# A change to a kernel

A Trainium2 kernel in Tile. Each change is traced through the code before it is run; then its result is given, and at the end why.

## The inputs

From the reference program:

~~~python
D_MODEL = 1024
BATCH = 1
SEQ = 512
DEPTH = 2
GRID_W = 64
CTX_LEN = 256
N_MIXERS = 2
GQA_HEADS = 16
GQA_KV_HEADS = 4
GQA_GROUP = GQA_HEADS // GQA_KV_HEADS
GQA_HEAD_DIM = D_MODEL // GQA_HEADS
MLA_HEADS = 16
MLA_Q_RANK = (3 * D_MODEL) // 8
MLA_KV_RANK = D_MODEL // 4
MLA_NOPE_DIM = 64
MLA_ROPE_DIM = 32
MLA_V_DIM = 64
FFN_HIDDEN = 4 * D_MODEL
ROPE_THETA = 10000.0
Q_BLOCK = 128
NORM_EPS = 1e-6
DEEPNORM_ALPHA = (2.0 * DEPTH) ** 0.25
DEEPNORM_BETA = (8.0 * DEPTH) ** -0.25
kernel_name = "hybrid_gqa_mla_deepnorm_dit"
_drawn_inputs = setup_inputs
def setup_inputs(seed: int = 0) -> dict:
    key = jax.random.key(seed)
    ks = jax.random.split(key, 20)
    d = D_MODEL
    n_a = (DEPTH + N_MIXERS - 1) // N_MIXERS
    n_b = DEPTH // N_MIXERS
    def w(k, shape, fan_in, gain=1.0):
        return jax.random.normal(k, shape, jnp.float32) * (gain * fan_in ** -0.5)
    def gain_vec(k, shape):
        return 1.0 + 0.02 * jax.random.normal(k, shape, jnp.float32)
    qkv_cols = (GQA_HEADS + 2 * GQA_KV_HEADS) * GQA_HEAD_DIM
    mla_in_cols = MLA_Q_RANK + MLA_KV_RANK + MLA_ROPE_DIM
    return {
        "x": jax.random.normal(ks[0], (BATCH, SEQ, d), jnp.float32),
        "c": jax.random.normal(ks[1], (BATCH, d), jnp.float32),
        "ctx": jax.random.normal(ks[2], (BATCH, CTX_LEN, d), jnp.float32),
        "c_ctx": jax.random.normal(ks[3], (d,), jnp.float32),
        "w_ada": w(ks[4], (DEPTH, d, 6 * d), d),
        "b_ada": 0.02 * jax.random.normal(ks[5], (DEPTH, 6 * d), jnp.float32),
        "ln_g": gain_vec(ks[6], (DEPTH, 2, d)),
        "ln_b": 0.02 * jax.random.normal(ks[7], (DEPTH, 2, d), jnp.float32),
        "mlp_w1": w(ks[8], (DEPTH, d, FFN_HIDDEN), d),
        "mlp_w2": w(ks[9], (DEPTH, FFN_HIDDEN, d), FFN_HIDDEN, DEEPNORM_BETA),
        "gqa_w_qkv": w(ks[10], (n_a, d, qkv_cols), d),
        "gqa_q_norm": gain_vec(ks[11], (n_a, GQA_HEAD_DIM)),
        "gqa_k_norm": gain_vec(ks[12], (n_a, GQA_HEAD_DIM)),
        "gqa_w_o": w(ks[13], (n_a, GQA_HEADS * GQA_HEAD_DIM, d), GQA_HEADS * GQA_HEAD_DIM, DEEPNORM_BETA),
        "mla_w_in": w(ks[14], (n_b, d, mla_in_cols), d),
        "mla_q_norm": gain_vec(ks[15], (n_b, MLA_Q_RANK)),
        "mla_kv_norm": gain_vec(ks[16], (n_b, MLA_KV_RANK)),
        "mla_w_uq": w(ks[17], (n_b, MLA_Q_RANK, MLA_HEADS * (MLA_NOPE_DIM + MLA_ROPE_DIM)), MLA_Q_RANK),
        "mla_w_ukv": w(ks[18], (n_b, MLA_KV_RANK, MLA_HEADS * (MLA_NOPE_DIM + MLA_V_DIM)), MLA_KV_RANK),
        "mla_w_o": w(ks[19], (n_b, MLA_HEADS * MLA_V_DIM, d), MLA_HEADS * MLA_V_DIM, DEEPNORM_BETA),
    }
def setup_inputs(seed=0):
    import zlib
    import numpy as np
    out = dict(_drawn_inputs(seed))
    spreads = {}
    factors = {'ctx': 4.716, 'gqa_q_norm': 8.0, 'gqa_k_norm': 8.0, 'mla_q_norm': 8.0, 'mla_kv_norm': 8.0}
    for name, (base, spread) in spreads.items():
        noise = np.random.default_rng([zlib.crc32(name.encode()), seed]).standard_normal(out[name].shape)
        drawn = base * np.exp(spread * noise) if base else spread * noise
        out[name] = __import__('jax').numpy.asarray(drawn.astype(out[name].dtype))
    for name, factor in factors.items():
        out[name] = (out[name] * factor).astype(out[name].dtype)
    return out
~~~

## The kernel

This version passes the check below. Parts that the changes do not touch are left out, as marked.

~~~python
import math
from contextlib import ExitStack
import numpy as np
import concourse.bass as bass
import concourse.tile as tile
from concourse import mybir
from concourse.masks import make_identity
from concourse._compat import with_exitstack
F32 = mybir.dt.float32
F32R = mybir.dt.float32r
AF = mybir.ActivationFunctionType
ALU = mybir.AluOpType
AX = mybir.AxisListType
PSUM = bass.MemoryType.PSUM
DRAM = bass.MemoryType.DRAM
P = 128
D = 1024
SEQ = 512
CTX = 256
NTOK = SEQ + CTX
NLT = SEQ // P
NCT = CTX // P
NT = NTOK // P
KD = D // P
HID = 4096
NH = HID // P
GRID_W = 64
THETA = 10000.0
EPS = 1e-6
ALPHA = 4.0 ** 0.25
G = 2
R = 2
@with_exitstack
def backbone(ctx, tc, a, out):
    nc = tc.nc
    def pool(stack, name, bufs=1, side="left", space=None):
        kw = {"space": space} if space is not None else {"side": side}
        return stack.enter_context(tc.tile_pool(name=name, bufs=bufs, reuse_waits="tile", **kw))
    const = pool(ctx, "const")
    wpool = pool(ctx, "wpool")
    dram = pool(ctx, "dram", space=DRAM)
    ps = pool(ctx, "ps", space=PSUM)
    def big():
        return ps.tile([P, 2, 512], F32, name="big", tag="big", bufs=2)
    def one():
        return ps.tile([P, 512], F32, name="one", tag="one", bufs=4)
    def split_hi(dst, src):
        return nc.scalar.copy(out=dst, in_=src)
    def split_lo(dst, src, hi):
        return nc.vector.tensor_tensor(out=dst, in0=src, in1=hi.bitcast(F32), op=ALU.subtract)
    def raw_tile(src, n):
        raw = wpool.tile([P, 1024], F32, name="raw", tag="raw", bufs=3)
        nc.sync.dma_start(raw[:, 0:n], src)
        return raw
    def weight(src, n=1024, wp=None, tiles=None, gate=None):
        raw = raw_tile(src, n)
        if gate is not None:
            nc.gpsimd.tensor_tensor(out=raw, in0=raw, in1=gate, op=ALU.mult)
        if tiles is not None:
            wh, wl = tiles
        elif wp is None:
            wh = wpool.tile([P, 1024], F32R, name="wh", tag="wh", bufs=6)
            wl = wpool.tile([P, 1024], F32R, name="wl", tag="wl", bufs=6)
        else:
            wh = wp.tile([P, 1024], F32R, name="wxh", tag="wxh", bufs=2)
            wl = wp.tile([P, 1024], F32R, name="wxl", tag="wxl", bufs=2)
        split_hi(wh[:, 0:n], raw[:, 0:n])
        split_lo(wl[:, 0:n], raw[:, 0:n], wh[:, 0:n])
        return wh, wl
    def mm3(o, lh, ll, rh, rl, start, stop):
        nc.tensor.matmul(o, lh, rh, start=start, stop=False)
        nc.tensor.matmul(o, lh, rl, start=False, stop=False)
        nc.tensor.matmul(o, ll, rh, start=False, stop=stop)
    cT = const.tile([P, KD, 2], F32, name="cT")
    nc.sync.dma_start(cT, a["cT"])
    ident = const.tile([P, P], F32, name="ident")
    make_identity(nc, ident)
    nhalf = const.tile([P, 8], F32, name="nhalf")
    nc.gpsimd.memset(nhalf, -0.5)
    scT = const.tile([P, KD, 32], F32, name="scT")
    nc.vector.memset(scT, 0.0)
    esc = const.tile([P, KD, 2], F32, name="esc")
# ... lines 83 to 86 left out
    gates = dram.tile([4, 2, D], F32, name="gates")
    modT = {}
    onehot = const.tile([P, 33], F32, name="onehot")
    nc.vector.memset(onehot, 0.0)
    nc.vector.memset(onehot[:, 1:2], 1.0)
    brows = [const.tile([P, 256], F32, name=f"brow{i}") for i in range(2)]
    for b in brows:
        nc.gpsimd.memset(b, 0.0)
    halves = [brows[0][:, 0:P], brows[0][:, P : 2 * P]]
    def ada_bias(src, n, queue=nc.sync):
        ring = halves if n == P else brows
        ring.append(ring.pop(0))
        b = ring[-1]
        for g in range(4):
            queue.dma_start(b[32 * g : 32 * g + 2, 0:n], src[g : g + 1, :].to_broadcast([2, n]))
        return b[:, 0:n]
    def ada_row(acc, b):
        row = const.tile([P, 256], F32, name="modrow", tag="modrow")[:, 0 : b.shape[1]]
        nc.vector.tensor_tensor(out=row, in0=acc, in1=b, op=ALU.add)
        return row
    def vec_bias(layer, v, half, n):
        w = D // n
        return ada_bias(a["b_ada"][layer, v, half * w : half * w + w].rearrange("(g c) -> g c", g=4), w // 4)
    def ada_finish(layer, v, half, n, o, bias):
        w = D // n
        q = w // 4
        row = ada_row(o[:, 0:q], bias)
        if v % 3 == 2:
            for g in range(4):
                c0 = half * w + g * q
                nc.sync.dma_start(gates[2 * layer + v // 3, :, c0 : c0 + q], row[32 * g : 32 * g + 2, :])
            return
        tp = o[:, 256 : 256 + q]
# ... lines 120 to 122 left out
        if (layer, v) not in modT:
            modT[layer, v] = const.tile([P, KD, 2], F32, name=f"modT{layer}{v}")
        mv = modT[layer, v].rearrange("p (n g j) s -> p n j g s", n=n, g=4)
        for s in range(2):
            nc.vector.tensor_copy(
                out=mv[:, half, :, :, s], in_=tp.rearrange("p (c g r) -> p c g r", c=m, g=4)[:, :, :, s]
            )
    def ada_pe(layer, v, ts, bias):
        o = []
        def step(k):
            if k == 0:
                o.append(one())
            for g in range(4):
                nc.tensor.matmul(
                    o[0][32 * g : 32 * g + 32, 0:256], scT[:, k, :], ts[k][:, g * 256 : g * 256 + 256],
                    start=(k == 0), stop=(k == KD - 1),
                )
        steps = [lambda k=k: step(k) for k in range(KD)]
        return steps + [lambda: ada_finish(layer, v, 0, 1, o[0], bias)]
    def ada_vec(layer, v, half, n, streams, pools, mult):
        w = D // n
        rawp, tmpp, accp = pools
        accs, bias = {}, []
        src = a["w_ada"][layer, v]
# ... lines 147 to 168 left out
        def end():
            o = one()
            q = w // 4
            for g in range(4):
                for i, s in enumerate(streams):
                    nc.tensor.matmul(
                        o[32 * g : 32 * g + 32, 0:q], onehot[:, 1 - s : 33 - s], accs[s][:, g * q : g * q + q],
                        start=(i == 0), stop=(i == len(streams) - 1),
                    )
            ada_finish(layer, v, half, n, o, bias[0])
        return [lambda k=k: step(k) for k in range(KD - 1)] + [lambda: (step(KD - 1), end)[1]]
    class Fill:
        def __init__(self, steps, lag):
            self.steps, self.lag, self.n, self.ends, self.after = steps, lag, 0, [], None
        def __call__(self, go=True):
            self.n += 1
            if self.ends and self.ends[0][0] <= self.n:
                self.ends.pop(0)[1]()
            if go and self.steps:
                with ExitStack() as order:
                    if self.after is not None:
                        order.enter_context(tc.issue_after(self.after))
                    more = self.steps.pop(0)()
                if more is not None:
                    self.ends.append((self.n + self.lag, more))
        def rest(self):
            while self.steps or self.ends:
                self()
    def mod_ab(layer, sub, ln):
        sh, sc = modT[layer, 3 * sub], modT[layer, 3 * sub + 1]
        A = const.tile([P, KD, 2], F32, name=f"modA{layer}{sub}")
        nc.vector.tensor_scalar_add(A, sc, 1.0)
        B = const.tile([P, KD, 2], F32, name=f"modB{layer}{sub}")
# ... lines 202 to 208 left out
        return A, B
    def rsqrt(dst, src, n, scale):
        nc.vector.tensor_scalar(
            out=dst, in0=src, scalar1=scale, scalar2=EPS, op0=ALU.mult, op1=ALU.add
        )
        nc.gpsimd.tensor_tensor(out=dst, in0=dst, in1=nhalf[:, 0:n], op=ALU.pow)
    def act_tiles(stack, n=NTOK):
        ap = pool(stack, "act", side="right")
        aH = ap.tile([P, KD, n], F32R, name="actH", tag="actH")
        aL = ap.tile([P, KD, n], F32R, name="actL", tag="actL")
        return aH, aL
    class LN:
        def __init__(self, stack, layer, sub, xbufs, gbufs):
            self.lp = pool(stack, "lnp", side="right")
            self.st_x = ExitStack()
            self.xp = pool(self.st_x, "lnx", side="right")
            self.xbufs, self.gbufs = xbufs, gbufs
            self.ln = 2 * layer + sub
            self.gate, self.gb = {}, {}
        def gate_tile(self, s):
            if s not in self.gate:
                g = self.lp.tile([P, D], F32, name=f"gate{s}", tag="gate", bufs=self.gbufs)
                nc.sync.dma_start(g, gates[self.ln, s : s + 1, :].to_broadcast([P, D]))
                self.gate[s] = g
            return self.gate[s]
        def x_tile(self, src=None):
            x = self.xp.tile([P, D], F32, name="xr", tag="xr", bufs=self.xbufs)
            if src is not None:
                nc.sync.dma_start(x, src)
            return x
        def stats(self, z):
            st = self.lp.tile([P, 2, 6], F32, name="st", tag="st", bufs=2)
            mv = self.lp.tile([P, 2], F32, name="mv", tag="mv", bufs=2)
            rs = self.lp.tile([P, 2], F32, name="rs", tag="rs", bufs=2)
            for h in range(2):
                nc.vector.bn_stats(st[:, h, :], z[:, h * 512 : (h + 1) * 512])
            nc.vector.bn_aggr(mv, st)
            rsqrt(rs[:, 0:1], mv[:, 1:2], 1, 1.0)
            nc.vector.tensor_scalar(
                out=rs[:, 1:2], in0=mv[:, 0:1], scalar1=rs[:, 0:1], scalar2=-1.0, op0=ALU.mult, op1=ALU.mult
            )
            return rs, mv[:, 0:1]
        def norm(self, z):
            rs, _ = self.stats(z)
            nc.scalar.activation(z, z, AF.Identity, scale=rs[:, 0:1], bias=rs[:, 1:2])
        def close_x(self):
            self.st_x.close()
        def gain(self, ln):
            for nm in ("ln_g", "ln_b"):
                t = self.xp.tile([P, D], F32, name=nm)
                nc.sync.dma_start(t, a[nm][ln : ln + 1, :].to_broadcast([P, D]))
                self.gb[nm] = t
        def affine(self, dst, zh, cs=slice(0, D), eng=None):
            eng = eng or nc.gpsimd
            eng.tensor_tensor(out=dst[:, cs], in0=zh[:, cs], in1=self.gb["ln_g"][:, cs], op=ALU.mult)
            eng.tensor_tensor(out=dst[:, cs], in0=dst[:, cs], in1=self.gb["ln_b"][:, cs], op=ALU.add)
# ... lines 265 to 292 left out
    def stream(t):
        return 1 if t < NCT else 0
    def x_rows(t):
        return a["ctx"][t * P : (t + 1) * P, :] if t < NCT else a["x"][(t - NCT) * P : (t - NCT + 1) * P, :]
# ... lines 297 to 302 left out
    KH = kvp.tile([P, 4, NTOK], F32R, name="KH")
    KL = kvp.tile([P, 4, NTOK], F32R, name="KL")
    V = kvp.tile([P, NT, 256], F32, name="V0")
    aH, aL = act_tiles(st_x)
    xp = pool(st_xin, "xp")
    mod00 = const.tile([P, 2, KD, 2], F32, name="mod00")
    A00 = const.tile([P, KD, 2], F32, name="modA00")
# ... lines 310 to 312 left out
    def ada_load(k):
        t = xp.tile([P, KD, 256], F32, name="sraw", tag="sraw", bufs=3)
        for h in range(2):
            ks = slice(h * 4, h * 4 + 4)
            nc.sync.dma_start(t[:, ks], a["w_ada00"][k, :, ks])
        return t
    def x_load(k):
        t = xp.tile([P, NTOK], F32, name="xin", tag="xin", bufs=3)
        nc.sync.dma_start(t, a["xT"][k])
        return t
    def ada_steps(t):
        for k in range(KD):
            for g in range(4):
                nc.tensor.matmul(
                    side[32 * g : 32 * g + 32, 0:64], scT[:, k, :], t[:, k, g * 64 : (g + 1) * 64],
                    start=(k == 0), stop=(k == KD - 1),
                )
    rows0 = {}
    def ada_row0(k):
        rows0[k] = ada_row(side[:, 0:64], bias00[k // 4][:, (k % 4) * 64 : (k % 4) * 64 + 64])
    def ada_done(k):
        tp = side[0:64, P : 2 * P]
        nc.tensor.transpose(tp, rows0.pop(k), ident)
        tv = tp.rearrange("p (v g r) -> p v g r", v=2, g=2)
        for g in range(2):
            nc.vector.tensor_copy(out=mod00[64 * g : 64 * g + 64, :, k, :], in_=tv[:, :, g, 0:2])
        nc.vector.tensor_scalar_add(A00[:, k], mod00[:, 1, k], 1.0)
    def x_act(k, x, between=lambda: None):
        v = xp.tile([P, NTOK], F32, name="xv", tag="xv", bufs=2)
        A, B = A00[:, k], mod00[:, 0, k]
        sl, sc = slice(CTX, NTOK), slice(0, CTX)
        nc.vector.tensor_scalar(
            out=v[:, sl], in0=x[:, sl], scalar1=A[:, 0:1], scalar2=B[:, 0:1], op0=ALU.mult, op1=ALU.add
        )
        nc.scalar.activation(v[:, sc], x[:, sc], AF.Identity, scale=A[:, 1:2], bias=B[:, 1:2])
        split_hi(aH[:, k, sl], v[:, sl])
        act_last[0] = split_hi(aH[:, k, sc], v[:, sc])
        split_lo(aL[:, k, sl], v[:, sl], aH[:, k, sl])
        between()
        act_last[1] = split_lo(aL[:, k, sc], v[:, sc], aH[:, k, sc])
    def qkv_mm(k, tiles, wts, accs):
        wh, wl = wts[k // 2]
        sl = slice((k % 2) * 512, (k % 2) * 512 + 512)
        for t in tiles:
            cols = slice(t * P, (t + 1) * P)
            mm3(accs[t], aH[:, k, cols], aL[:, k, cols], wh[:, sl], wl[:, sl], k == 0, k == KD - 1)
    act_last = [None, None]
    with tc.manual_schedule(engines={nc.tensor.engine, nc.scalar.engine, nc.vector.engine}):
# ... lines 361 to 363 left out
        xs = x_load(0)
        wraw, wts0 = [], []
        def weight0(k):
            cs = slice((k % 2) * 512, (k % 2) * 512 + 512)
            raw, (wh, wl) = wraw[-1], wts0[-1]
            split_hi(wh[:, cs], raw[:, cs])
            split_lo(wl[:, cs], raw[:, cs], wh[:, cs])
        def weight0_load(i):
            wraw.append(raw_tile(a["w_qkv"][i], 1024))
            wts0.append([wpool.tile([P, 1024], F32R, name=nm, tag=nm, bufs=6) for nm in ("wh", "wl")])
        weight0_load(0)
        ada_steps(ts)
        ada_row0(0)
        ada_done(0)
        x_act(0, xs, lambda: weight0(0))
        for k in range(KD):
            if k < KD - 1:
                ts = ada_load(k + 1)
                xs = x_load(k + 1)
# ... lines 383 to 385 left out
                ada_row0(k + 1)
                qkv_mm(k, [2], wts0, accs)
                ada_done(k + 1)
                x_act(k + 1, xs, lambda: weight0(k + 1))
                qkv_mm(k, [3, 4, 5, 0, 1], wts0, accs)
            else:
                qkv_mm(k, [2, 3, 4, 5, 0, 1], wts0, accs)
    started = ExitStack()
    for ins in act_last:
        started.enter_context(tc.issue_after(ins.ins))
    st_xin.close()
    lngT = const.tile([P, 4, KD], F32, name="lngT")
    nc.sync.dma_start(lngT, a["lngT"])
    lnbT = const.tile([P, 4, KD], F32, name="lnbT")
    nc.sync.dma_start(lnbT, a["lnbT"])
    qo = pool(st_qo, "qo")
    def qo_tile(name):
        return qo.tile([P, NT, P], F32, name=name, tag="qo", bufs=9)
    st_ad = ExitStack()
    adp = pool(st_ad, "adp")
    def ada_raw(src):
        t = adp.tile([P, 512], F32, name="araw", tag="araw", bufs=2)
        nc.sync.dma_start(t, src)
        return t
    ada_pools = (
        ada_raw, lambda: adp.tile([P, 512], F32, name="atmp", tag="atmp"),
        lambda s: adp.tile([P, 512], F32, name="aacc", tag="aacc", bufs=4),
# ... lines 413 to 419 left out
    qp = pool(st_qkv, "qp")
    rope = raw_tile(a["rope_gqa"].rearrange("p a t d -> p (a t d)"), 512)[:, 0:512]
    rope = rope.rearrange("p (a t d) -> p a t d", a=2, t=NLT)
    gq = qp.tile([P, 2, 64], F32, name="gq")
    for i, nm in enumerate(("gqa_q_norm", "gqa_k_norm")):
        nc.sync.dma_start(gq[:, i, :], a[nm].to_broadcast([P, 64]))
    nc.vector.tensor_scalar_mul(gq[:, 0, :], gq[:, 0, :], 64.0 ** -0.5)
    RT = qp.tile([P, 2, 2, NLT, 64], F32, name="RT")
# ... lines 428 to 439 left out
    def norm_a(src, n):
        sq = qp.tile([P, 512], F32, name="sq", tag="sq")
        nc.scalar.activation(sq[:, 0 : n * 64], src, AF.Square)
        ss = qp.tile([P, 8], F32, name="ss", tag="ss", bufs=4)[:, 0:n]
        nc.vector.tensor_reduce(
            out=ss, in_=sq[:, 0 : n * 64].rearrange("p (h d) -> p h d", d=64), axis=AX.X, op=ALU.add
        )
        rsqrt(ss, ss, n, 1.0 / 64)
        return ss
    gp_last = [None]
    def norm_b(src, ss, n, t, i):
        qn = qp.tile([P, 8, 64], F32, name="qn", tag="qn", bufs=2)[:, 0:n]
# ... lines 452 to 457 left out
        ra = qp.tile([P, 8, 64], F32, name="ra", tag="ra", bufs=2)[:, 0:n]
        rb = qp.tile([P, 8, 64], F32, name="rb", tag="rinv")[:, 0:n]
# ... lines 460 to 472 left out
    def k_post(t, raw, ss):
        cols = slice(t * P, (t + 1) * P)
        ra, rb = norm_b(raw, ss, 4, t, 1)
        kd = kp.tile([P, 512], F32, name="kd", tag="kd", bufs=2).rearrange("p (h j d) -> p h j d", h=4, j=2)
# ... lines 477 to 480 left out
        def transposed():
            tp = one()
            for h in range(4):
                nc.tensor.transpose(tp[:, h * P : (h + 1) * P], kd[:, h].rearrange("p j d -> p (j d)"), ident)
            tv = tp.rearrange("p (h c) -> p h c", h=4)
            split_hi(KH[:, :, cols], tv)
            split_lo(KL[:, :, cols], tv, KH[:, :, cols])
        late.append(transposed)
    def q_post(ch, t, acc, ss):
        ra, rb = norm_b(acc, ss, 8, t, 0)
        for j in range(4):
            pr = (ch - 1) * 4 + j
            if pr not in q_tiles:
                q_tiles[pr] = qo_tile(f"q{pr}")
            dst = q_tiles[pr][:, t, :].rearrange("p (h d) -> p h d", h=2)
            hs = slice(2 * j, 2 * j + 2)
            in1 = gq[:, 0, :].unsqueeze(1).to_broadcast([P, 2, 64]) if rb is None else rb[:, hs]
            op = ALU.mult if rb is None else ALU.add
            nc.vector.tensor_tensor(out=dst, in0=ra[:, hs], in1=in1, op=op)
    def q_split(q, QS, lo, n):
        tp = one()
        for j in range(n):
            nc.tensor.transpose(tp[:, j * P : (j + 1) * P], q[:, lo + j, :], ident)
        cs = slice(lo * P, (lo + n) * P)
        w = n * P
        split_hi(QS[0][0:64, cs], tp[0:64, 0:w])
        split_lo(QS[0][64:128, cs], tp[0:64, 0:w], QS[0][0:64, cs])
        split_hi(QS[1][64:128, cs], tp[64:128, 0:w])
        split_lo(QS[1][0:64, cs], tp[64:128, 0:w], QS[1][64:128, cs])
    kraw, pend, QS0 = {}, [], []
    st_k = ExitStack()
    kp = pool(st_k, "kp")
# ... lines 513 to 518 left out
    for ch in range(1, 3):
        wts = [weight(a["w_qkv"][ch * 4 + i]) for i in range(4)]
        started.close()
        for t in range(NT):
# ... lines 523 to 525 left out
                acc = pair[:, t % 2, :]
            else:
                acc = one()
            for k in range(KD):
                qkv_mm(k, [t], wts, {t: acc})
            if len(late) > 1 or (late and ch == 2):
                late.pop(0)()
            if ch == 2 and t in (3, 4):
                if not QS0:
                    QS0 += [wpool.tile([P, NTOK], F32R, name="QS0", tag="wl", bufs=6) for h in range(2)]
                q_split(q_tiles[0], QS0, 0 if t == 3 else 3, 3)
            now = pend
            pend = [lambda ch=ch, t=t, acc=acc, ss=norm_a(acc, 8): q_post(ch, t, acc, ss)]
            if kraw:
                kt, raw = kraw.popitem()
                pend.append(lambda kt=kt, raw=raw, ss=norm_a(raw, 4): k_post(kt, raw, ss))
            for f in now:
                f()
            if ch == 2 and t == 2:
                assert not late
                st_k.close()
    def early_weights(src, ws, n, i0, i1, step, at):
        def load(k):
            ws.append(raw_tile(src[k], 1024))
        def split(k):
            raw = ws[k]
            wh, wl = (wpool.tile([P, 1024], F32R, name=nm, tag=nm, bufs=6) for nm in ("wh", "wl"))
            tc.keep_in_program_order(split_hi(wh, raw))
            tc.keep_in_program_order(split_lo(wl, raw, wh))
            ws[k] = wh, wl
        for k in range(n):
            at.setdefault(i0 + step * k, []).append(lambda k=k: load(k))
            at.setdefault(i1 + step * k, []).append(lambda k=k: split(k))
    class Attn:
        def __init__(self, stack, nact, side):
            self.ap = pool(stack, "ap", side=side)
            self.nact = nact
        def softmax(self, S, ntile, width, sm):
            ap = self.ap
            nm = ap.tile([P, 2], F32, name="nm", tag="nm", bufs=3)
            pt = ap.tile([P, 768], F32, name="prob", tag="prob", bufs=4)
            pv = pt[:, 0 : 2 * width].rearrange("p (b w) -> p b w", b=2)
            sv = S[:, :, 0:width]
            if ntile == 1:
                nc.vector.tensor_reduce(out=nm[:, 0:1], in_=sv, axis=AX.XY, op=ALU.max, negate=True)
                nc.scalar.activation(pv, sv, AF.Exp, bias=nm[:, 0:1], accum_out=sm)
            else:
                nc.vector.tensor_reduce(out=nm, in_=sv, axis=AX.X, op=ALU.max, negate=True)
                for i in range(2):
                    nc.scalar.activation(
                        pv[:, i], sv[:, i], AF.Exp, bias=nm[:, i : i + 1], accum_out=sm[:, i : i + 1]
                    )
            return pt
        def transposed(self, pts, PT, nact):
            for i in range(PT.shape[1] // 2):
                tp = one()
                for j in range(4):
                    k = 2 * i + j // 2
                    nc.tensor.transpose(tp[:, j * P : (j + 1) * P], pts[j % 2][:, k * P : (k + 1) * P], ident)
                dst = PT[:, 2 * i : 2 * i + 2].rearrange("p n h c -> p (n h c)")
                if i < nact:
                    nc.scalar.copy(out=dst, in_=tp)
                else:
                    nc.vector.tensor_copy(out=dst, in_=tp)
        def values(self, PT, sums, v, kts, dst):
            env = {}
            def sums_of():
                env["acc"] = one()
                nc.vector.reciprocal(sums, sums)
                env["rb"] = rb = self.ap.tile([P, 2, 2, 64], F32, name="rb", tag="rinv")
                nc.scalar.copy(out=rb, in_=sums.unsqueeze(3).to_broadcast([P, 2, 2, 64]))
            def blocks(ns):
                if ns[0] == 0:
                    sums_of()
                acc = env["acc"]
                for n in ns:
                    for hh in range(2):
                        nc.tensor.matmul(
                            acc[64 * hh : 64 * hh + 64, 0:256], v(kts[n], hh), PT[:, :, n, hh, :],
                            start=(n == 0), stop=(n == len(kts) - 1),
                        )
            def end():
                acc = env["acc"]
                rb = env["rb"].rearrange("p i h c -> p i (h c)")
                for i in range(2):
                    nc.tensor.transpose(acc[:, 256 + i * P : 256 + (i + 1) * P], rb[:, i, :], ident)
                r = self.ap.tile([P, 256], F32, name="rinv", tag="rinv")
                nc.scalar.copy(out=r, in_=acc[:, 256:512])
                nc.vector.tensor_tensor(
                    out=dst, in0=acc[:, 0:256].rearrange("p (t c) -> p t c", t=2),
                    in1=r.rearrange("p (t c) -> p t c", t=2), op=ALU.mult,
                )
# ... lines 618 to 620 left out
        def run(self, first, prep, scores, vcol, o_of, npair, ctx_scores, fill, at):
# ... lines 622 to 628 left out
            def score(p, hf, q, h):
                S = big()
                if (p, hf) not in sums:
                    sums[p, hf] = self.ap.tile([P, 2, 2], F32, name="sm", tag="sm", bufs=4)
                if hf is None:
                    ctx_scores(state[p], h, S)
                    return self.softmax(S, 2, CTX, sums[p, hf][:, :, h])
                scores(state[p], h, NCT + hf * 2 + q, S)
                return self.softmax(S, 1, 384, sums[p, hf][:, q, h : h + 1])
            def turn(p, hf, q, pts):
                if hf is None:
                    PT[p, hf] = t = self.ap.tile([P, 2, NCT, 2, P], F32, name="pC", tag="pC")
                    self.transposed(pts, t.rearrange("p t n h c -> p (t n) h c"), 1)
                    return
                if q == 0:
                    PT[p, hf] = self.ap.tile([P, 2, NT, 2, P], F32, name="pT", tag="pT", bufs=2)
                self.transposed(pts, PT[p, hf][:, q], self.nact)
            with tc.manual_schedule(engines={nc.tensor.engine}):
                while rounds or last or av or ends:
# ... lines 648 to 664 left out
                    av = av[1:]
                    if last and (last[0][1] is None or last[0][2] == 1):
                        p, hf = last[0][:2]
                        lo = 0 if hf is None else NCT + hf * 2
                        av += self.values(
                            PT[p, hf], sums[p, hf],
                            lambda kt, hh, p=p: vcol(kt, 2 * p + hh), range(NCT if hf is None else NT),
                            o_of(p)[:, lo : lo + 2, :],
                        )
                    last = now
                    for i in (n, n + 1):
                        if fill is not None:
                            fill(i % 5 < 2)
                        for f in at.get(i, []):
                            f()
                    n += 2
                if fill is not None:
                    fill.rest()
    st_x.close()
# ... lines 684 to 686 left out
    def prep0(pr):
        QS = att.ap.tile([P, 2, NTOK], F32R, name="QS", tag="QS", bufs=2)
        QS = [QS[:, h, :] for h in range(2)]
        return (pr, QS), [lambda lo=lo: q_split(q_tiles[pr], QS, lo, 3) for lo in (0, 3)]
    o_tiles = {}
    def o_of0(pr):
        if pr not in o_tiles:
            o_tiles[pr] = qo_tile(f"o{pr}")
        return o_tiles[pr]
    def ctx_scores0(st, h, S):
        pr, QS = st
        kv = pr // 2
        for i in range(2):
            lhsT = QS[h][:, i * P : (i + 1) * P]
            nc.tensor.matmul(S[:, i, 0:CTX], lhsT, KL[:, kv, 0:CTX], start=True, stop=False)
            nc.tensor.matmul(S[:, i, 0:CTX], lhsT, KH[:, kv, 0:CTX], start=False, stop=True)
    def scores0(st, h, qt, S):
        pr, QS = st
        kv = pr // 2
        lhsT = QS[h][:, qt * P : (qt + 1) * P]
        for c in range(2):
            cs = slice(c * 384, c * 384 + 384)
            nc.tensor.matmul(S[:, c, 0:384], lhsT, KL[:, kv, cs], start=True, stop=False)
            nc.tensor.matmul(S[:, c, 0:384], lhsT, KH[:, kv, cs], start=False, stop=True)
    phase[0] = "pool"
    ada_ts, ada_bias4 = [], vec_bias(0, 4, 0, 1)
    for k in range(KD):
        t = wpool.tile([P, D], F32, name="ada", tag="wh" if k < 6 else "wl", bufs=6)
        nc.sync.dma_start(t, a["w_ada"][0, 4, k])
        ada_ts.append(t)
    for f in pend:
        f()
    fill.after = gp_last[0].ins
    st_qkv.close()
    w_o0, at = [], {}
    for i, f in enumerate(ada_pe(0, 4, ada_ts, ada_bias4)):
        at.setdefault(0 + i, []).append(f)
    early_weights(a["w_o0"], w_o0, 6, 40, 46, 5, at)
    att.run(
        (0, QS0), prep0, scores0, lambda kt, h: V[:, kt, (h // 4) * 64 : (h // 4) * 64 + 64], o_of0, 8,
        ctx_scores0, fill, at,
    )
    st_ad.close()
    wx = pool(st_wx, "wx")
    xres = [dram.tile([NTOK, D], F32, name=f"xres{i}") for i in range(3)]
    def out_proj(layer, wsrc, early, tiles, col0, o_of, x_src, x_dst, wxp, aH, aL, A, B, lnst, zst, x_ln):
        zp = pool(zst, "zp", side="right")
        ln = LN(lnst, layer, 0, 2, 1)
        if x_ln is not None:
            ln.gain(x_ln)
        wts = early + [weight(wsrc[k]) for k in range(len(early), 6)]
        temp = lambda: zp.tile([P, 512], F32, name="v", tag="v", bufs=2)
        ln.gate_tile(stream(tiles[0]))
        zs, late = [], []
        for t in tiles:
            s = stream(t)
            oh, ol = [], []
            for k in range(KD):
                h = ln.lp.tile([P, P], F32R, name="oh", tag="oh", bufs=12)
                l = ln.lp.tile([P, P], F32R, name="ol", tag="ol", bufs=12)
                split_hi(h, o_of(k)[:, t, :])
                split_lo(l, o_of(k)[:, t, :], h)
                oh.append(h)
                ol.append(l)
            if len(wts) < KD:
                wts += [weight(wsrc[k], wp=wxp) for k in range(6, KD)]
            z = zp.tile([P, D], F32, name="z", tag="z", bufs=3)
            x = ln.x_tile(x_src(t))
            if x_ln is not None:
                ln.affine(x, x)
            g = ln.gate_tile(s)
            acc = [one(), one()]
            for k in range(KD):
                wh, wl = wts[k]
                for hf in range(2):
                    cs = slice(hf * 512, hf * 512 + 512)
                    nc.tensor.matmul(acc[hf], oh[k], wh[:, cs], start=(k == 0), stop=False)
                    nc.tensor.matmul(acc[hf], oh[k], wl[:, cs], start=False, stop=False)
                for hf in range(2):
                    cs = slice(hf * 512, hf * 512 + 512)
                    nc.tensor.matmul(acc[hf], ol[k], wh[:, cs], start=False, stop=(k == KD - 1))
            while late:
                late.pop(0)()
# ... lines 770 to 772 left out
            nc.vector.scalar_tensor_tensor(
                out=z, in0=x, scalar=ALPHA, in1=z, op0=ALU.mult, op1=ALU.add
            )
            ln.norm(z)
            nc.sync.dma_start(x_dst[t * P : (t + 1) * P, :], z)
            zs.append(z)
            if len(zs) == 2:
                col = (t - 1) * P - col0
# ... lines 781 to 784 left out
    def mlp(layer, tiles, aH, aL, x_src, late, zst, lnst, fill, before_tail, finish):
        nt = len(tiles)
        ntok = nt * P
        n = NH // G
        st = ExitStack()
        hp = pool(st, "hp")
        ups = {}
        def up(c):
            if c not in ups:
                ws = [weight(a["mlp_w1"][layer, c * G + j]) for j in range(G)]
                if nt == 6:
                    Hs = [big()[:, :, 0:384] for j in range(G)]
                    parts = [[(H[:, i, :], i * 384, i * 384 + 384) for i in range(2)] for H in Hs]
                else:
                    H = big()
                    Hs = [H[:, j : j + 1, :] for j in range(G)]
                    parts = [[(h[:, 0, i * 256 : i * 256 + 256], i * 256, i * 256 + 256) for i in range(2)] for h in Hs]
                    if c > 1:
                        parts = [[(h[:, 0, :], 0, 512)] for h in Hs]
                ups[c] = (ws, Hs, parts)
            return ups[c]
        def up_mm(c, which=None, js=range(G), hooks={}):
            ws, Hs, parts = up(c)
            for j in js:
                wh, wl = ws[j]
                for i, (o, s, e) in enumerate(parts[j]):
                    if which is not None and i != which:
                        continue
                    for k in range(KD):
                        ks = slice(k * P, (k + 1) * P)
                        for f in hooks.get(k, []):
                            f()
                        mm = nc.tensor.matmul(o, wh[:, ks], aH[:, k, s:e], start=(k == 0), stop=False)
                        if k in hooks:
                            tc.keep_in_program_order(mm)
                        nc.tensor.matmul(o, wh[:, ks], aL[:, k, s:e], start=False, stop=False)
                        nc.tensor.matmul(o, wl[:, ks], aH[:, k, s:e], start=False, stop=(k == KD - 1))
        def up_end(c):
            out_h = []
            for Hv in up(c)[1]:
                r = hp.tile([P, ntok], F32, name="r", tag="r", bufs=2)
                rv = r.rearrange("p (c w) -> p c w", c=Hv.shape[1])
                nc.scalar.activation(rv, Hv, AF.Relu)
                nc.vector.tensor_tensor(out=r, in0=r, in1=r, op=ALU.mult)
                hh = hp.tile([P, ntok], F32R, name="hh", tag="hh", bufs=G * R)
                hl = hp.tile([P, ntok], F32R, name="hl", tag="hl", bufs=G * R)
                split_hi(hh, r)
                split_lo(hl, r, hh)
                out_h.append((hh, hl))
            return out_h
        def w2_of(c, gate=None):
            return [weight(a["mlp_w2"][layer, c * G + j], gate=gate) for j in range(G)]
        def down(i, hid, w2):
            accs = [one(), one()]
            cols = slice(i * P, (i + 1) * P)
            m = len(hid)
            for hf in range(2):
                cs = slice(hf * 512, hf * 512 + 512)
                for j in range(m):
                    mm3(
                        accs[hf], hid[j][0][:, cols], hid[j][1][:, cols], w2[j][0][:, cs], w2[j][1][:, cs],
                        j == 0, j == m - 1,
                    )
            return accs
        def temp():
            return hp.tile([P, ntok], F32, name="r", tag="r", bufs=2)[:, 0:512]
# ... lines 851 to 853 left out
        after, n_late = [], len(late)
        def act_step():
            after[:] = late.pop(0)()
        hooks = {}
        for k in range(n_late):
            hooks.setdefault(((5, 5, 7, 7) if layer == 0 else (2, 2, 7, 7))[k], []).append(act_step)
        up_mm(first[-1], 0, [G - 1], hooks)
        for c in first:
# ... lines 862 to 865 left out
        yacc = [yp.tile([P, D], F32, name=f"yacc{t}") for t in range(nt)]
        ln = LN(lnst, layer, 1, 2, 2)
        ln.gain(2 * layer)
        fill = Fill(fill(ln), 0)
        nfill = -(-len(fill.steps) // (n - R - 1))
        for c in range(n - R):
            with ExitStack() as order:
                for ins in after if c == 0 else []:
                    order.enter_context(tc.issue_after(ins))
                w2 = w2_of(c)
                if c + 1 not in hid:
                    up(c + 1)
            if c + 1 not in hid:
                up_mm(c + 1)
                hid[c + 1] = up_end(c + 1)
# ... lines 881 to 933 left out
    def fill0(ln):
        steps = []
        pools = (lambda src: raw_tile(src, 1024), None, lambda s: ln.x_tile())
        mult = lambda k, s: "dve" if s == 0 and k > 0 else "act"
        steps += ada_vec(0, 5, 0, 1, (0, 1), pools, mult)
        for v in range(6):
            steps += ada_vec(
                1, v, 0, 1, (0, 1) if v < 2 else (0,), pools, mult if v < 2 else lambda k, s: "act"
            )
        return steps
    st_c, st_ln, st_tail = ExitStack(), ExitStack(), ExitStack()
    cp = pool(st_c, "cp")
    CKH = cp.tile([P, 2, NTOK], F32R, name="CKH")
    CKL = cp.tile([P, 2, NTOK], F32R, name="CKL")
    kpe = cp.tile([P, NT, 32], F32, name="kpe")
    gkvT = cp.tile([P, 2], F32, name="gkvT")
# ... lines 950 to 957 left out
        def transposed():
            tp = one()
            for j in range(n):
                nc.tensor.transpose(tp[:, j * P : (j + 1) * P], cn[:, j * P : (j + 1) * P], ident)
            v3 = v.rearrange("p (k c) -> p k c", k=n)
            nc.vector.tensor_tensor(
                out=v3, in0=tp[:, 0:w].rearrange("p (k c) -> p k c", k=n),
                in1=gT.unsqueeze(2).to_broadcast([P, n, P]), op=ALU.mult,
            )
            cols = slice(col, col + P)
            split_hi(dH[:, :, cols], v3)
            split_lo(dL[:, :, cols], v3, dH[:, :, cols])
        late.append(transposed)
    def before0(ln, temp, yacc):
        tp = pool(st_tail, "kvx", side="right")
        hl = [tp.tile([P, 576], F32R, name=f"wkv{i}") for i in range(2)]
        w = [weight(a["w_in_kv"][i], 864) for i in range(2)] + [weight(a["w_in_kv"][2, :, 0:576], 576, tiles=hl)]
        env.update(ln=ln, temp=temp, yacc=yacc, A=mod_ab(1, 0, 1), w=w, tp=tp)
    def kv_tile(t):
# ... lines 977 to 984 left out
        ss = env["ln"].lp.tile([P, 2], F32, name="rs", tag="rs", bufs=2)[:, 0:1]
        b = env["tp"].tile([P, 512], F32, name="lrk", tag="lrk", bufs=3)
# ... lines 987 to 993 left out
        def act(p):
            for f in ln.to_act(y[2 * p : 2 * p + 2], p * 256, stream(2 * p), A, B, aH, aL, env["temp"], (0, 2)):
                f()
# ... lines 997 to 1013 left out
    kpt = cqp.tile([P, NT, P], F32, name="kpt")
    nc.gpsimd.memset(kpt, 0.0)
    rope1 = cqp.tile([P, 2, NLT, 64], F32, name="rope1")
    nc.sync.dma_start(rope1, a["rope_mla"])
    gqT = cqp.tile([P, 3], F32, name="gqT")
    nc.sync.dma_start(gqT, a["mla_q_normT"])
    nc.vector.tensor_scalar_mul(gqT, gqT, 96.0 ** -0.5)
    CQH = cqp.tile([P, 3, SEQ], F32R, name="CQH")
    CQL = cqp.tile([P, 3, SEQ], F32R, name="CQL")
    late = []
    wcq = [weight(a["w_in_q"][i], 768) for i in range(4)]
    for t in range(NCT, NT):
# ... lines 1026 to 1038 left out
        b = cqp.tile([P, 2, 384], F32, name="lrq", tag="lrq", bufs=3)
        ss = cqp.tile([P, 1], F32, name="ss1", tag="ss1", bufs=2)
# ... lines 1041 to 1044 left out
    for t in range(NT):
# ... lines 1046 to 1050 left out
        ra = cqp.tile([P, 32], F32, name="kra", tag="kra", bufs=2)
        rb = cqp.tile([P, 32], F32, name="krb", tag="krb", bufs=2)
# ... lines 1053 to 1062 left out
    V1 = kvp.tile([P, NT, D], F32, name="V1")
    KB = []
    for i in range(2):
        kh = kvp.tile([P, 2, NTOK], F32R, name=f"KPH{i}")
        kl = kvp.tile([P, 2, NTOK], F32R, name=f"KPL{i}")
# ... lines 1068 to 1071 left out
    def rope_keys(lo, n):
        tp = one()
        for j in range(n):
            nc.tensor.transpose(tp[:, j * P : (j + 1) * P], kpt[:, lo + j, :], ident)
        cs = slice(lo * P, (lo + n) * P)
        w = n * P
        for kh, kl in KB:
            for r0, h in ((64, 0), (32, 1)):
                rs_ = slice(r0, r0 + 32)
                split_hi(kh[rs_, h, cs], tp[rs_, 0:w])
                split_lo(kl[rs_, h, cs], tp[rs_, 0:w], kh[rs_, h, cs])
# ... lines 1083 to 1099 left out
    def prep1(pr):
        kh, kl = KB[pr % 2]
        ws = slice(pr * P, (pr + 1) * P)
        q = q1[pr]
        QH = aq.tile([P, 2, SEQ], F32R, name="QH", tag="QH", bufs=2)
        QL = aq.tile([P, 2, SEQ], F32R, name="QL", tag="QL", bufs=2)
        def kstep(c):
            acc = one()
            cs = slice(c * 384, c * 384 + 384)
            for k in range(2):
                mm3(acc[:, 0:384], wk[k][0][:, ws], wk[k][1][:, ws], CKH[:, k, cs], CKL[:, k, cs], k == 0, k == 1)
            for r0, h in ((0, 0), (64, 1)):
                rs_ = slice(r0, r0 + 64)
                split_hi(kh[rs_, h, cs], acc[rs_, 0:384])
                split_lo(kl[rs_, h, cs], acc[rs_, 0:384], kh[rs_, h, cs])
        def qstep(h):
            tp = one()
            for t in range(NLT):
                nc.tensor.transpose(tp[:, t * P : (t + 1) * P], q[:, t, h * 64 : h * 64 + P], ident)
            split_hi(QH[:, h, :], tp)
            split_lo(QL[:, h, :], tp, QH[:, h, :])
        return (kh, kl, QH, QL), [lambda c=c: kstep(c) for c in range(2)] + [lambda h=h: qstep(h) for h in range(2)]
    begin = []
    for c in range(4):
        for j in range(2):
            q1[2 * c + j] = qo.tile([P, NLT, 192], F32, name=f"q1_{2 * c + j}", tag="qo1", bufs=9)
        for t in range(NLT):
# ... lines 1127 to 1139 left out
            ra = cqp.tile([P, 2, 64], F32, name="qra", tag="qra", bufs=2)
            rb = cqp.tile([P, 2, 64], F32, name="qrb", tag="qrb", bufs=2)
# ... lines 1142 to 1158 left out
    def scores1(st, h, qt, S):
        kh, kl, QH, QL = st
        cols = slice((qt - NCT) * P, (qt - NCT + 1) * P)
        for c in range(2):
            cs = slice(c * 384, c * 384 + 384)
            nc.tensor.matmul(S[:, c, 0:384], QL[:, h, cols], kh[:, h, cs], start=True, stop=False)
        for c in range(2):
            cs = slice(c * 384, c * 384 + 384)
            nc.tensor.matmul(S[:, c, 0:384], QH[:, h, cols], kl[:, h, cs], start=False, stop=False)
            nc.tensor.matmul(S[:, c, 0:384], QH[:, h, cols], kh[:, h, cs], start=False, stop=True)
    o1 = {}
    def o_of1(pr):
        if pr not in o1:
            o1[pr] = qo.tile([P, NT, P], F32, name=f"o1_{pr}", tag="qo1", bufs=9)
        return o1[pr]
# ... lines 1174 to 1193 left out
    def before1(ln, temp, yacc):
        ln.xp = pool(st_tail1, "lnx1", side="right")
        ln.gain(3)
# ... lines 1197 to 1220 left out
def _rope_tables(axis_dim):
    n = np.arange(SEQ)
    inv = (THETA ** (-np.arange(0, axis_dim, 2, dtype=np.float32) / np.float32(axis_dim))).astype(np.float32)
    cos, sin = [], []
    for pos in (n // GRID_W, n % GRID_W):
        ang = pos.astype(np.float32)[:, None] * inv[None, :]
        c, s = np.cos(ang), np.sin(ang)
        cos += [c, c]
        sin += [-s, s]
    t = np.stack([np.concatenate(cos, 1), np.concatenate(sin, 1)])
    return np.ascontiguousarray(t.reshape(2, NLT, P, -1).transpose(2, 0, 1, 3), dtype=np.float32)
def _layout(i):
    f = {k: np.asarray(v) for k, v in i.items()}
    def units(w, cols, per):
        w = w[:, cols]
        k = w.shape[0] // P
        return w.reshape(k // per, per, P, -1).transpose(0, 2, 1, 3).reshape(k // per, P, -1)
# ... lines 1238 to 1280 left out
def kernel(**inputs):
# ... lines 1282 to 1285 left out
    aps = {
        k[3:-5]: nc.dram_tensor(k, v.shape, mybir.dt.from_np(v.dtype), kind="ExternalInput").ap()
        for k, v in arrays.items()
    }
    out = nc.dram_tensor("out_0_dram", (SEQ, D), F32, kind="ExternalOutput").ap()
# ... lines 1291 to 1295 left out
~~~

## The check

Each version is built for the chip and then run in the instruction-level simulator with its race detector on. The run must end, and the outputs must be finite and agree with the reference within bounds. A version can fail by a data race, a semaphore race, a deadlock, NaN or inf, wrong values, a read of memory that it has not written, or a refusal by the build. The simulator fills memory that was never written with NaN and refuses most reads of bytes that still belong to an earlier tile. Tile gives a tile its slot at its first write; tiles of one tag take their slots in the order in which the code first writes them, while other ready work may be reordered; a deadlock over slots is found when the kernel is built.

## Change 1, to the kernel above

~~~diff
--- before.py
+++ after.py
@@ -66,6 +66,14 @@
             wl = wp.tile([P, 1024], F32R, name="wxl", tag="wxl", bufs=2)
         split_hi(wh[:, 0:n], raw[:, 0:n])
         split_lo(wl[:, 0:n], raw[:, 0:n], wh[:, 0:n])
+        return wh, wl
+    def weight_dma(src):
+        raw = raw_tile(src, 1024)
+        wh = wpool.tile([P, 1024], F32R, name="wh", tag="wh", bufs=6)
+        wl = wpool.tile([P, 1024], F32R, name="wl", tag="wl", bufs=6)
+        split_hi(wh, raw)
+        nc.scalar.mul(wl, wh.bitcast(F32), -1.0)
+        nc.gpsimd.dma_start(out=wl, in_=src, accum_op=ALU.add)
         return wh, wl
     def mm3(o, lh, ll, rh, rl, start, stop):
         nc.tensor.matmul(o, lh, rh, start=start, stop=False)
@@ -370,7 +378,7 @@
             split_lo(wl[:, cs], raw[:, cs], wh[:, cs])
         def weight0_load(i):
             wraw.append(raw_tile(a["w_qkv"][i], 1024))
-            wts0.append([wpool.tile([P, 1024], F32R, name=nm, tag=nm, bufs=6) for nm in ("wh", "wl")])
+            wts0.append([wpool.tile([P, 1024], F32R, name=nm, tag=nm, bufs=m) for nm, m in (("wh", 6), ("wl", 6))])
         weight0_load(0)
         ada_steps(ts)
         ada_row0(0)
@@ -549,7 +557,7 @@
             ws.append(raw_tile(src[k], 1024))
         def split(k):
             raw = ws[k]
-            wh, wl = (wpool.tile([P, 1024], F32R, name=nm, tag=nm, bufs=6) for nm in ("wh", "wl"))
+            wh, wl = (wpool.tile([P, 1024], F32R, name=nm, tag=nm, bufs=m) for nm, m in (("wh", 6), ("wl", 6)))
             tc.keep_in_program_order(split_hi(wh, raw))
             tc.keep_in_program_order(split_lo(wl, raw, wh))
             ws[k] = wh, wl
@@ -791,7 +799,7 @@
         ups = {}
         def up(c):
             if c not in ups:
-                ws = [weight(a["mlp_w1"][layer, c * G + j]) for j in range(G)]
+                ws = [weight_dma(a["mlp_w1"][layer, c * G + j]) for j in range(G)]
                 if nt == 6:
                     Hs = [big()[:, :, 0:384] for j in range(G)]
                     parts = [[(H[:, i, :], i * 384, i * 384 + 384) for i in range(2)] for H in Hs]
@@ -833,7 +841,7 @@
                 out_h.append((hh, hl))
             return out_h
         def w2_of(c, gate=None):
-            return [weight(a["mlp_w2"][layer, c * G + j], gate=gate) for j in range(G)]
+            return [weight_dma(a["mlp_w2"][layer, c * G + j]) if gate is None else weight(a["mlp_w2"][layer, c * G + j], gate=gate) for j in range(G)]
         def down(i, hid, w2):
             accs = [one(), one()]
             cols = slice(i * P, (i + 1) * P)
~~~

### Trace

1. The diff, hunk by hunk.
   - Hunk 1 adds `weight_dma(src)`. It uses one `raw` tile (tag `raw`, 3 slots), one `wh` and one `wl` (F32R [128, 1024], 6 slots each), an ACT copy, an ACT multiply by -1.0, and an accumulating DMA on the gpsimd queue from DRAM into `wl`.
   - Hunk 2, `weight0_load`: `bufs=6` becomes `bufs=m` over `(("wh", 6), ("wl", 6))`.
   - Hunk 3, `early_weights.split`: the same rewrite.
   - Hunk 4, `up`: `mlp_w1` tiles come from `weight_dma`.
   - Hunk 5, `w2_of`: `mlp_w2` tiles come from `weight_dma` when `gate is None`, otherwise from `weight` as before.

2. Hunks 2 and 3. The comprehension yields `("wh", 6)` then `("wl", 6)`, so two tiles with the old names, tags and counts come out in the same order. Unpacking `wh, wl = (...)` still receives two. Nothing changes in slots or space.

3. Names and shapes in `weight_dma`. `raw_tile(src, 1024)` fills `raw[:, 0:1024]`, the whole tile, so `split_hi(wh, raw)` reads only written bytes. The old calls were `weight(a["mlp_w1"][layer, c*G+j])` with the default `n=1024`, so `src` already matched [128, 1024]. The accumulating DMA uses the same `src` against a full `wl`, so the shapes agree. `weight_dma` is defined in `backbone` before `mlp` and closes over `wpool` and `raw_tile`. The `bufs` counts agree with the other users of the tags.

4. Arithmetic. Old: wl = round(raw - wh). New: `nc.scalar.mul(wl, wh.bitcast(F32), -1.0)` gives -wh. As wh already holds an F32R value, its negation needs no rounding. The DMA then adds src, the same DRAM bytes that filled raw, giving src - wh. For a weight 0.0312345 whose wh is 0.031235, -wh is written and the sum leaves about -5e-7, the old residue. Whether the final store rounds to F32R or leaves fp32 bits affects only low bits of an already small term.

5. Does the addition happen before any narrowing of src? If src were narrowed to F32R first, the sum would be exactly 0 and the correction `mm3(... rl ...)` would vanish, leaving single-pass weight precision. The Trainium skill describes the inline collective-compute unit as an elementwise reduction of two streams, and does not say at which point a cast is applied. The code fixes `src` as F32 and `wl` as F32R, both four bytes. No printed line shows an early narrowing, so this stays an open risk towards wrong values.

6. Legality of the DMA. The Trainium skill's DMA page ties both accumulate and cast to the gpsimd-issued path, and says that a float32r destination always casts. `nc.gpsimd.dma_start(out=wl, in_=src, accum_op=ALU.add)` is on that path. Destination is SBUF, source is DRAM, and no PSUM is involved. Each partition row is 1024 elements, contiguous, with the partition as dim 0. It is not stated whether accumulate and cast may be combined, so a refusal remains possible without a printed line that produces it.

7. Is the accumulate ordered with the other accesses of `wl`? The page warns that an accumulating DMA reads its destination and writes it later, and that a write in between is lost. Accesses of one `wl` in order: the ACT multiply writes, the DMA reads and writes, matmuls read in `up_mm` or `down`. All name the same tile, so Tile records a write-after-write edge from ACT to DMA and a read-after-write edge from DMA to TensorE, the latter on the DMA's full completion. Each destination element is named once. No second accumulate touches the slot until its release, which depends on all accessors including the DMA. `src` is an ExternalInput that no printed line writes. No unordered pair appears.

8. Engines for the ACT multiply. `wh` is written by the copy and read by the multiply, both on ACT; Tile tracks that dependence as well. The bitcast keeps four-byte elements in SBUF, and the constant -1.0 is an immediate. The tail matmul operand `wl` is last written under dtype F32R, as it was under `split_lo`.

9. Slots, first trip. `up(c)` with G=2 takes raw 0 and 1, wh 0 and 1, wl 0 and 1. `w2_of(c)` takes the next two of each. With `up(c+1)` that makes six of each tag live, the same as before: each wl is freed by the matmuls that freed it earlier. First writes in code order are wh, wl, wh, wl; `wl` is now first written on ACT and not on DVE, yet its place in the ring order is unchanged.

10. Middle trip, c=5: could ACT block on a `wl` slot while the releasing matmul needs a later ACT operation? Before, ACT already blocked on the paired `wh` slot. In `weight_dma` both have one slot each per weight, and `mm3` reads wh and wl in the same group, so the pair is released together. The matmuls that free them need `hid` splits from `up_end`, which the code places earlier. No new cycle forms from that pair.

11. The gpsimd queue. The DMA waits for an ACT multiply. Other gpsimd work includes `rsqrt`'s `pow`, `affine`, and the gated multiply in `weight`. Could ACT's `norm` wait on a `pow` behind the DMA, while the DMA waits on a later ACT multiply? Tile places instructions on queues in an order that respects dependences and free slots, and neither engine is under a printed `manual_schedule` during the MLP. A queue order with the DMA ahead of its multiply's prerequisites is therefore not produced by the printed lines. Parts of `mlp` are left out and not guessed at.

12. Last trip. `n - R` is 14, so the printed loop ends at c=13; the tail is left out. Gated calls use `weight`, whose DRAM source does not match the gated raw; the conditional correctly keeps them off `weight_dma`, since src - wh would then omit the gate.

13. `issue_after(ins)` around `w2_of` adds NoSync edges only on `ins`'s engine. The multiply on ACT may receive one, and the DMA is downstream of it. Here an edge to an earlier instruction creates no cycle. The raw tile loses its DVE reader, so it is freed sooner.

14. Space: no tag, count or pool grows. The 16 KiB descriptor scratch is a fixed carveout, and each DMA covers 128 rows of 4 KiB.

15. Weighing. No certain fault was met. The riskiest new access is the accumulating DMA into the F32R `wl`; its order is closed by the shared tile between `nc.scalar.mul(wl, ...)` and the DMA. What remains open is the combination of accumulate with an F32R destination: a refusal first, wrong values second. The forecast is that the version passes, with moderate confidence.

Verdict before the run: it passes the check (chance of passing: 60 in 100).

### Result

The version passed the check. It also gave the right result on a Trainium2 chip.

## Why change 1 passed

A near version was refused by the build:

~~~text
ValueError: Not enough space for pool "qp" with 16.625 kb per partition, max_allocated=0 in MemoryType.SB. There was 14.84375 kb per partition left
  Pool allocated at kernel.py:39
  line 1305, in kernel: backbone(tc, aps, out)
~~~

From that version to this one (the hunks that bear on the fault; one other is left out):

~~~diff
--- before.py
+++ after.py
@@ -31,5 +31,4 @@
 G = 2
 R = 2
-WL = 8
 @with_exitstack
 def backbone(ctx, tc, a, out):
@@ -62,5 +61,5 @@
         elif wp is None:
             wh = wpool.tile([P, 1024], F32R, name="wh", tag="wh", bufs=6)
-            wl = wpool.tile([P, 1024], F32R, name="wl", tag="wl", bufs=WL)
+            wl = wpool.tile([P, 1024], F32R, name="wl", tag="wl", bufs=6)
         else:
             wh = wp.tile([P, 1024], F32R, name="wxh", tag="wxh", bufs=2)
@@ -69,15 +68,11 @@
         split_lo(wl[:, 0:n], raw[:, 0:n], wh[:, 0:n])
         return wh, wl
-    def weight_dma(src, gate=None):
-        wl = wpool.tile([P, 1024], F32R, name="wl", tag="wl", bufs=WL)
-        raw = wl.bitcast(F32)
-        nc.sync.dma_start(raw, src)
-        if gate is not None:
-            nc.gpsimd.tensor_tensor(out=raw, in0=raw, in1=gate, op=ALU.mult)
+    def weight_dma(src):
+        raw = raw_tile(src, 1024)
         wh = wpool.tile([P, 1024], F32R, name="wh", tag="wh", bufs=6)
+        wl = wpool.tile([P, 1024], F32R, name="wl", tag="wl", bufs=6)
         split_hi(wh, raw)
-        nh = wpool.tile([P, 1024], F32, name="nh", tag="raw", bufs=3)
-        nc.scalar.mul(nh, wh.bitcast(F32), -1.0)
-        nc.gpsimd.dma_start(out=raw, in_=nh, accum_op=ALU.add)
+        nc.scalar.mul(wl, wh.bitcast(F32), -1.0)
+        nc.gpsimd.dma_start(out=wl, in_=src, accum_op=ALU.add)
         return wh, wl
     def mm3(o, lh, ll, rh, rl, start, stop):
@@ -384,5 +379,5 @@
         def weight0_load(i):
             wraw.append(raw_tile(a["w_qkv"][i], 1024))
-            wts0.append([wpool.tile([P, 1024], F32R, name=nm, tag=nm, bufs=m) for nm, m in (("wh", 6), ("wl", WL))])
+            wts0.append([wpool.tile([P, 1024], F32R, name=nm, tag=nm, bufs=m) for nm, m in (("wh", 6), ("wl", 6))])
         weight0_load(0)
         ada_steps(ts)
@@ -546,5 +541,5 @@
             if ch == 2 and t in (3, 4):
                 if not QS0:
-                    QS0 += [wpool.tile([P, NTOK], F32R, name="QS0", tag="wl", bufs=WL) for h in range(2)]
+                    QS0 += [wpool.tile([P, NTOK], F32R, name="QS0", tag="wl", bufs=6) for h in range(2)]
                 q_split(q_tiles[0], QS0, 0 if t == 3 else 3, 3)
             now = pend
@@ -563,5 +558,5 @@
         def split(k):
             raw = ws[k]
-            wh, wl = (wpool.tile([P, 1024], F32R, name=nm, tag=nm, bufs=m) for nm, m in (("wh", 6), ("wl", WL)))
+            wh, wl = (wpool.tile([P, 1024], F32R, name=nm, tag=nm, bufs=m) for nm, m in (("wh", 6), ("wl", 6)))
             tc.keep_in_program_order(split_hi(wh, raw))
             tc.keep_in_program_order(split_lo(wl, raw, wh))
@@ -725,5 +720,5 @@
     ada_ts, ada_bias4 = [], vec_bias(0, 4, 0, 1)
     for k in range(KD):
-        t = wpool.tile([P, D], F32, name="ada", tag="wh" if k < 6 else "wl", bufs=6 if k < 6 else WL)
+        t = wpool.tile([P, D], F32, name="ada", tag="wh" if k < 6 else "wl", bufs=6)
         nc.sync.dma_start(t, a["w_ada"][0, 4, k])
         ada_ts.append(t)
~~~

The riskiest access is `nc.gpsimd.dma_start(out=wl, in_=src, accum_op=ALU.add)`, because it reads `wl` and writes it back later. `nc.scalar.mul(wl, wh.bitcast(F32), -1.0)` writes the same tile before it, and the matmuls read that tile after it. Tile, which generates all semaphores from tile accesses, therefore orders the three. The sum is `src - wh`, the old residue, and gated weights stay on `weight`.

The near version shows a space limit. There the tag `wl` had `bufs=WL` with `WL = 8`. One [128, 1024] slot takes 4 KiB per partition, so two more slots take 8 KiB. The message says that pool `qp` needs 16.625 KiB and 14.84375 KiB was left, short by 1.78125 KiB. With `bufs=6` in every use of `wl`, and `("wl", 6)` in the two comprehensions, the 8 KiB return: 22.84375 KiB left by that sum, 6.21875 KiB to spare. The rule that a pool must fit comes from the message, and the slot sizes come from the code. The passing version's own total is not printed.

The trace in hindsight. The forecast was right. Step 7 decided it, with step 14 (`no tag, count or pool grows`) closing the space question, which holds against the six-slot kernel.

Step 10 is false for `mlp_w1` where it says that "`mm3` reads wh and wl in the same group" and that the freeing matmuls need `hid` splits: `up_mm` issues its own three matmuls, on `aH` and `aL`, and in the printed lines of `mlp` only `down` calls `mm3` and reads `hid`. The release argument stands, since those three read both tiles. Step 9 is false in "six of each tag live" for `raw`, which has 3 slots; the count holds for `wh` and `wl`.

The result settles the doubt in step 6: the build accepts accumulation into an F32R destination. It settles step 5 so far as the outputs stay within bounds, in the simulator and on the chip; where the rounding falls remains unshown. Step 11 rested partly on left-out lines of `mlp`.

To carry over. When a change replaces a subtraction by an accumulating DMA, check that the seed write, the DMA and the readers all name one tile, and that gated sources are excluded. When it touches a tag's `bufs`, multiply the added slots by the slot size against the space that later pools need.
